# A change to a kernel

A Trainium2 kernel in raw Bass. Each change is traced through the code before it is run; then its result is given, and at the end why.

## The inputs

From the reference program:

~~~python
D_MODEL = 1024
BATCH = 1
SEQ = 256
DEPTH = 1
GRID_W = 64
MEM_LEN = 256
HG_HEADS = 8
HG_DIM = 128
HG_WIDTH = HG_HEADS * HG_DIM
HG_CHUNK = 64
NA_HEADS = 8
NA_DIM = 64
NA_WIDTH = NA_HEADS * NA_DIM
NA_KH = 8
NA_KW = 16
CA_HEADS = 4
CA_DIM = 128
CA_WIDTH = CA_HEADS * CA_DIM
N_BRANCH = 3
D_FF = 2816
CONV_W = 3
EPS = 1e-6
F_FLOOR = 1e-12
MASK_NEG = -1e30
IN_SIZES = (HG_WIDTH,) * 5 + (NA_WIDTH,) * 3 + (CA_WIDTH,) + (D_MODEL,) * N_BRANCH
IN_COLS = sum(IN_SIZES)
DEPTH_2 = 2
N_MIXERS = 2
N_RWKV_LAYERS = (DEPTH_2 + 1) // 2
N_GMLP_LAYERS = DEPTH_2 // 2
N_MEM = 256
RWKV_HEAD = 64
RWKV_HEADS = D_MODEL // RWKV_HEAD
LORA_DECAY = 64
LORA_AAA = 64
LORA_GATE = 160
GN_EPS = 64e-5
GMLP_CHUNK = 128
GMLP_WIDTH = 2 * D_MODEL
GMLP_GROUP_DIM = 128
GMLP_GROUPS = GMLP_WIDTH // GMLP_GROUP_DIM
XATTN_HEADS = 4
XATTN_HEAD_DIM = D_MODEL // XATTN_HEADS
RMS_EPS = 1e-6
_drawn_inputs = setup_inputs
def setup_inputs(seed=0):
    out = dict(first_inputs(seed))
    for name, value in second_inputs(seed + 1).items():
        if name != "x":
            out[name + "_2"] = value
    return out
def setup_inputs(seed=0):
    import zlib
    import numpy as np
    out = dict(_drawn_inputs(seed))
    spreads = {}
    factors = {'norm_mix': 3.487,
     'hg_gnorm': 4.847,
     'na_rpb': 3.557,
     'mem_norm': 8.0,
     'conv_b': 5.129,
     'mem_norm_2': 6.436,
     'xattn_norm_2': 8.0,
     'rwkv_w1_2': 4.467,
     'rwkv_w2_2': 4.595,
     'rwkv_k_k_2': 3.447,
     'rwkv_ln_b_2': 8.0,
     'gmlp_v_norm_2': 6.969,
     'ffn2_norm_2': 3.661,
     'gmlp_b_s_2': 2.883}
    for name, (base, spread) in spreads.items():
        noise = np.random.default_rng([zlib.crc32(name.encode()), seed]).standard_normal(out[name].shape)
        drawn = base * np.exp(spread * noise) if base else spread * noise
        out[name] = __import__('jax').numpy.asarray(drawn.astype(out[name].dtype))
    for name, factor in factors.items():
        out[name] = (out[name] * factor).astype(out[name].dtype)
    return out
~~~

## The kernel

This version passes the check below. Parts that the changes do not touch are left out, as marked.

~~~python
from contextlib import ExitStack
import numpy as np
import concourse.bass as bass
from concourse import mybir
F32 = mybir.dt.float32
F32R = mybir.dt.float32r
I32 = mybir.dt.int32
ALU = mybir.AluOpType
ACT = mybir.ActivationFunctionType
AX = mybir.AxisListType.X
P = 128
D = 1024
KT = D // P
T = 256
TB = T // P
FF = 2816
FIT = FF // 256
HT = FF // P
FP = KT * T
HG_H, HG_D = 8, 128
NA_H, NA_D, NA_COLS, NA_WIN = 8, 64, 64, 16
CA_H, CA_D = 4, 128
XA_H, XA_D = 4, 256
RW_H, RW_D, CH = 16, 64, 64
# ... lines 25 to 31 left out
LEVELS = (32, 16, 8, 4, 2, 1)
BANKS = 4
# ... lines 34 to 72 left out
SEG, BLK = {}, {}
_seg = _blk = 0
for _name, _banks, _blocks in SEGMENTS:
    SEG[_name], BLK[_name] = _seg, _blk
# ... lines 77 to 101 left out
class Half:
    def __init__(self, whole, part):
        self.whole, self.part = whole, part
    def __getitem__(self, at):
        rows, cols = at
        first, last = cols.start or 0, FP if cols.stop is None else cols.stop
# ... lines 108 to 126 left out
def build(nc, a):
    ctx = ExitStack()
    with ctx:
# ... lines 130 to 132 left out
        def both(name, pages=1):
            at = -(-nc.sbuf_base // 32) * 32
            plain = sb(name, [P, pages * FP])
# ... lines 136 to 150 left out
        t.page = [t.pages[:, i * FP:(i + 1) * FP] for i in range(N_PAGES)]
# ... lines 152 to 159 left out
        t.ps = ctx.enter_context(nc.psum_tensor("ps", [P, 8, 512], F32))
# ... lines 161 to 178 left out
def cst(t, name, rows=P):
# ... lines 180 to 182 left out
def par(t, name, i=0, n=1):
# ... lines 184 to 187 left out
def load_program(sp, a, t, s):
    def load(n, slot, first=False):
# ... lines 190 to 193 left out
    half = FP // 2
# ... lines 195 to 200 left out
    load(1, 1, first=True)
    sp.dma_start(t.x[:], a.x_t).then_inc(s["x_in"], 16)
    sp.dma_start(t.const[:, P:N_CONST], a.consts[:, P:N_CONST]).then_inc(s["consts_in"], 16)
    def bias(n):
        row, h = n // NA_H, n % NA_H
        part = slice(NA_COLS * (1 - row % 2), NA_COLS * (2 - row % 2))
        dst = t.page[14 + row // 2][part, :].rearrange("p (h r c) -> p h r c", h=NA_H, r=4)
# ... lines 208 to 223 left out
def tensor_program(pe, t, s):
    ps = t.ps
    def split_mm(out, w, act, start, stop, weights_move=False):
        for q, (x, y) in enumerate(((0, 0), (0, 1), (1, 0))):
            left, right = (act[y], w[x]) if weights_move else (w[x], act[y])
            mm = pe.matmul(out, left, right, start=start and q == 0, stop=stop and q == 2, skip_group_check=True)
        return mm
    def idle_products(bank, count, fresh=True):
# ... lines 232 to 240 left out
    def up_piece(n, bank, b, hf, act, name=None, at_=None):
        if hf == 0:
            bank_free(n)
        w = piece(b, hf) if at_ is None else piece(*at_)
        for kk in range(4):
            k = 4 * hf + kk
            operand_part(name, k)
            for j in range(2):
                cols = slice(kk * 256 + j * P, kk * 256 + (j + 1) * P)
                mm = split_mm(ps[:, bank, j * T:(j + 1) * T], [x[:, cols] for x in w],
                              [x[:, k * T:(k + 1) * T] for x in act],
                              start=hf == 0 and j == 0 and kk == 0, stop=k == KT - 1)
        mm.then_inc(s["piece_done"], 1)
    def token_piece(n, bank, b, hf, act, name=None):
# ... lines 255 to 279 left out
    def up_block(n, bank, b, act, name=None, between=lambda: None):
        for hf in range(2):
# ... lines 282 to 284 left out
    def wide_block(n, bank, b, name=None, between=lambda: None):
        bank_free(n + 1)
        for hf in range(2):
# ... lines 288 to 305 left out
    def token_block(n, bank, b, act, name=None):
        for hf in range(2):
            token_piece(n, bank, b, hf, act, name)
    def half_project(seg, act, first, count=2):
# ... lines 310 to 318 left out
    def project(seg, act, first=0, n=4, groups=1, token=False, name=None):
        n0, b0 = SEG[seg] + first, BLK[seg] + first
        body = token_block if token else up_block
        if groups > 1:
            with pe.Fori(0, groups) as i:
                for k in range(n):
                    body(i * n + (n0 + k), (n0 + k) % BANKS, At(i * n + (b0 + k), b0 + k), act)
            return
        for k in range(n):
            body(n0 + k, (n0 + k) % BANKS, b0 + k, act, None if k else name)
# ... lines 329 to 334 left out
        parts, bank = norm_partial(t, name), 6 if name == "mem2" else 4
# ... lines 336 to 345 left out
    def ffn(f, seg, name):
# ... lines 347 to 362 left out
        for bank in range(4, 8):
# ... lines 364 to 379 left out
        last = b + 3 * FIT - 1
# ... lines 381 to 434 left out
    def attention(head, between, ahead):
        def scores(heads):
            made = [(g, head(g)) for g in heads]
# ... lines 438 to 456 left out
        def mix(heads):
            made = [(g, head(g)) for g in heads]
            for g, a in made:
                if a.mix_ready:
                    pe.wait_ge(s["u_evac"], a.mix_ready)
# ... lines 462 to 486 left out
    half = FP // 2
# ... lines 488 to 500 left out
        a.rows = slice(0, P)
# ... lines 502 to 528 left out
        at_ = WOVEN + k // 2
# ... lines 530 to 538 left out
    def scores_free(i):
# ... lines 540 to 543 left out
        last = i - 4 if i < 16 else 2 * i - 19
        if last < 4:
            pe.wait_ge(s["hg_taken"], last + 1)
        else:
            pe.wait_ge(s["hg_kept"], last - 3)
    def step_scores(i):
        level, hh = HG_STEPS[i]
        keys, queries = hg_buf(t, i)
        if level == "same":
            pe.wait_ge(s["hg_ksum"], 1)
            pe.wait_ge(s["u_evac"], SEG["w_in"] + 12)
# ... lines 555 to 571 left out
        at_ = step_block(i)
# ... lines 573 to 612 left out
    for hf in range(2):
        w = piece(b, hf)
        for kk in range(4):
            k = 4 * hf + kk
            for bank, name, part in ((4, "rw_w", 0), (5, "rw_a", 0), (6, "rw_g", 1)):
                cols = slice(kk * 256 + part * P, kk * 256 + (part + 1) * P)
                mm = split_mm(ps[:, bank, 0:T], [x[:, cols] for x in w],
                              [x[:, k * T:(k + 1) * T] for x in mix_parts(t, name)], start=k == 0, stop=k == KT - 1)
        mm.then_inc(s["piece_done"], 1)
    w = piece(b + 1, 0)
    for k in range(KT):
        mm = split_mm(ps[:, 7, 0:T], [x[:, k * P:(k + 1) * P] for x in w],
                      [x[:, k * T:(k + 1) * T] for x in mix_parts(t, "rw_g")], start=k == 0, stop=k == KT - 1)
    mm.then_inc(s["piece_done"], 1)
    def read_block(k):
        n, b = SEG["rw_r"] + k, BLK["rw_r"] + 1 + k
        for hf in range(2):
            at_ = (BLK["rw_r"] + hf, 1 - hf) if k == 0 else (b, hf)
            up_piece(n, n % BANKS, b, hf, mix_parts(t, "rw_r"), None if k else "rw_r", at_)
# ... lines 632 to 661 left out
    project("mem2_v", mem2, n=1, token=True)
    for q in range(4):
        pe.wait_ge(s["rw_bonus_in"], q + 1)
        if q == 0:
            pe.wait_ge(s["lora_out"], 9)
        pe.matmul(ps[:, 4 + q, :], cst(t, "head_ones"), t.work[:, q * 512:(q + 1) * 512],
                  start=True, stop=True).then_inc(s["rw_bonus_sum"], 1)
    token_pair("mem2_v", mem2, 1)
    def turn_tokens(q):
# ... lines 671 to 698 stand in the diff
    rows = (slice(0, CH), slice(CH, P))
    def home(c, par):
        return rows[par if c % 2 else 1 - par]
    AR = t.pages[:, 3 * FP:11 * FP].rearrange("p (k n) -> p k n", k=2)
    def chunk_units(g):
        for u in range(4):
            for par, tok in enumerate(halves(2 * g + u // 2, u % 2)):
                for e in range(2):
                    yield u, par, tok, e
    def joint_matrices(g, left):
        bank = 4 * (g % 2) + 2
        for u, par, tok, e in chunk_units(g):
            made = ps[rows[par], bank + e, :].rearrange("p (k n) -> p k n", k=2)[:, :, u * CH:(u + 1) * CH]
# ... lines 712 to 728 stand in the diff
        pe.wait_ge(s["rw_plain"], reads_taken(g))
        joint_matrices(g, K).then_inc(s["rw_kp"], 1)
    def crossed():
        for u in range(4):
            for turn in range(2):
# ... lines 734 to 743 stand in the diff
        bank, y, inv = 4 * (g % 2) + 2, rw_product(t, g), rw_inverse(t, g)
        for u in range(4):
            for first in range(2):
                for turned in range(2):
                    for par, e in ((0, first), (1, 1 - first)):
                        across = rows[1 - par]
                        at_, x = (4 * e + u) * CH, e * 512 + 256 + u * CH
                        made, kept = y[across, at_:at_ + CH], inv[across, x:x + CH]
                        left, right = (made, kept) if turned else (kept, made)
                        mm = pe.matmul(ps[rows[par ^ turned], bank + turned, (4 * e + u) * CH:(4 * e + u + 1) * CH],
                                       left, right, start=True, stop=True)
        mm.then_inc(s["rw_z"], 1)
    def invert_last(g):
        bank, y, inv = 4 * (g % 2) + 2, rw_product(t, g), rw_inverse(t, g)
        for b in range(2):
            for e in range(2):
                for par in range(2):
                    for odd in range(2):
                        u, across = 2 * odd + b, rows[1 - par]
                        at_, x, out_ = (4 * e + u) * CH, e * 512 + 256 + u * CH, (2 * e + b) * CH
# ... lines 764 to 800 stand in the diff
    def used(b, c, e):
        at_ = b * D + scan_col(c, e)
        return slice(at_, at_ + CH)
    def rhs_at(n_, c):
        at_ = n_ * P + c % 4 // 2 * CH
        return slice(at_, at_ + CH)
    def value_part(n_, c, e, start):
        par, b = n_ % 2, n_ // 2
        return pe.matmul(ps[home(c, par), 2 * (c // 4) + e, rhs_at(n_, c)], unit(RW_M(t), c, e, b)[rows[par]],
# ... lines 810 to 828 left out
    def state_part(n_, p):
        par, b = n_ % 2, n_ // 2
        pe.wait_ge(s[f"rw_s{p}"], n_)
        for c in stream(p):
            tok = halves(c, b)[par]
            for e in range(2):
                mm = pe.matmul(ps[home(c, par), 2 * p + e, rhs_at(n_, c)], A[rows[e], tok],
# ... lines 836 to 838 left out
    def solve(n_, p):
        par, b = n_ % 2, n_ // 2
        pe.wait_ge(s[f"rw_rhs_sb{p}"], n_ + 1)
        for h in range(2):
            for e in range(2):
                for odd in range(2):
                    c = 4 * p + 2 * h + odd
                    at_, out_ = p * 256 + e * P + h * CH, 256 + (2 * e + h) * CH
                    mm = pe.matmul(ps[rows[par], 4 + 2 * p + odd, out_:out_ + CH], rw_turned(t, c, e, b)[home(c, par)],
# ... lines 848 to 851 left out
        par, b = n_ % 2, n_ // 2
# ... lines 853 to 860 left out
    def read(n_, c, e, left, right):
        key = (c // 2, e)
        at_ = c % 2 * T + n_ * CH
        mm = pe.matmul(ps[rows[e], c // 2, at_:at_ + CH], left, right, start=key not in begun, stop=False,
# ... lines 865 to 867 left out
    def read_tokens(half_, turn):
        for b in range(TB):
            for source, matrix in ((vt, RW_RK(t)), (usb, RW_RB(t))):
# ... lines 871 to 877 left out
    def read_state(n_):
        for c in range(KT):
            for e in range(2):
                mm = read(n_, c, e, rw_state(t, n_)[rows[e], c * CH:(c + 1) * CH],
                          R[rows[e], halves(c, n_ // 2)[n_ % 2]])
# ... lines 883 to 888 stand in the diff
        key_part(0, p)
    pe.wait_ge(s["rw_phase"], 1)
    value_parts(1).then_inc(s["rw_phase"], 1)
    for n_ in range(NCH):
        for p in range(2):
# ... lines 894 to 906 left out
        mm = read_state(n_)
# ... lines 908 to 923 left out
    project("rw_o", (t.page_r[10], t.page_r[7]), name="rw_o")
    def memory_heads(i):
        g0 = NA_H + CA_H + XA_H * i
        def scores(h):
            pe.wait_ge(s["u_evac"], SEG[f"xq{i}"] + h + 1)
# ... lines 929 to 934 left out
        def turn(h):
            pe.wait_ge(s["att_prob"], g0 + h + 1)
            if h >= 2:
                pe.wait_ge(s["att_turned_sb"], g0 + h - 1)
# ... lines 939 to 943 left out
        def mix(h):
            pe.wait_ge(s["att_turned_sb"], g0 + h + 1)
            if h >= 2:
                pe.wait_ge(s["att_low"], g0 + h - 1)
# ... lines 948 to 994 left out
    for first in range(0, 8, 2):
# ... lines 996 to 1036 left out
        mm = pe.matmul(ps[:, 4, 0:T], cst(t, "ones"), final_partial(t, q), start=q == 0, stop=q == 3)
# ... lines 1038 to 1040 left out
        self.number, self.first = number, first
# ... lines 1042 to 1054 left out
    page = HIDDEN_PAGES[min(f, 2)][k // 4]
    return t.page_r[page][:, k % 4 * 2 * T:(k % 4 + 1) * 2 * T]
def hidden_pair(t, f, st):
    page = HIDDEN_PAGES[min(f, 2)][st // 2]
    both = t.page_r[page][:, st % 2 * 4 * T:(st % 2 + 1) * 4 * T].rearrange("p (k a t) -> p k a t", a=2, t=T)
# ... lines 1060 to 1064 left out
def mix_parts(t, name):
    i = mix_slot(name)
    return t.page_r[10 + i], t.page_r[1 + i]
# ... lines 1068 to 1075 left out
HG_STEPS = [(level, hh) for level in ("same", 64, *LEVELS, 128) for hh in range(2)]
# ... lines 1077 to 1086 left out
def split_pair(t, first, second, m):
    base = t.pages[:, first:first + m]
    return bass.AP(tensor=base.tensor, offset=base.offset,
                   ap=[list(base.ap[0]), [2 * m, 512 // m], [second - first + m, 2], [1, m]])
def strided_pair(t, first, second):
    base = t.pages[:, first:first + 1]
    return bass.AP(tensor=base.tensor, offset=base.offset, ap=[list(base.ap[0]), [second - first, 2], [2, 512]])
# ... lines 1094 to 1113 left out
def memory_bank(i, kind, h):
    free = [(SEG[f"xo{i}"] + k) % BANKS for k in range(BANKS)]
    return {"score": (4, 5, free[0], free[1]), "turned": (6, free[2]) * 2, "out": (7, free[3]) * 2}[kind][h]
def att_turned(t, g):
    return t.page[13][:, 1024 + (g % 2) * 512:1024 + (g % 2 + 1) * 512]
def inv_at(g, lv):
    return lv * 2 + (g // 2 * 2 * (len(LEVELS) - 1) + g % 2)
# ... lines 1121 to 1124 left out
def kept_at(g, lv):
    return lv * 2 + (g // 2 * 2 * (len(LEVELS) - 2) + g % 2)
def unit(page, c, e, b):
    at = (c // 2 * 8 + e * 4 + c % 2 * 2 + b) * CH
    return page[:, at:at + CH]
def group(page, g):
    return page[:, g * 512:(g + 1) * 512]
# ... lines 1132 to 1140 stand in the diff
    return group(t.sq[:, :], g % 2)
# ... lines 1142 to 1148 stand in the diff
def rw_rhs(t):
    return t.page[9][:, 0:1024]
def rw_state(t, n):
    return t.page[11][:, (n - 1) * 512:n * 512]
def used_pairs(t, rows, b, p):
    at = b * D + p * 512
# ... lines 1155 to 1161 left out
def norm_table(t, s):
    x, h, seg = t.x[:, :], t.h[:, :], SEG
    low = Half(t.norm[:, :], 1)
    up = lambda n, f: (s["x_up"], 4 * f + 2, 2)
    rows = {
        "mem": (t.page[0], (s["mem_in"], 16, 0), ("mem_norm", 0), t.page[1]),
        "mix0": (x, (s["x_in"], 16, 0), ("norm_mix", 0), low),
        "ffn0": (x, (s["u_evac"], seg["w_out"] + 2, 2), ("norm_ffn", 0), h),
# ... lines 1170 to 1172 left out
        "x0": (x, (s["u_evac"], seg["rw_o"] + 2, 2), ("xattn_norm_2", 0), h),
        "ffn2": (x, (s["u_evac"], seg["xo0"] + 2, 2), ("ffn2_norm_2", 0), h),
        "ffn3": (x, (s["x_up"], 8 + 2, 2), ("ffn1_norm_2", 8), h),
        "mix2": (x, (s["x_up"], 12 + 2, 2), ("mix_norm_2", 8), low),
        "x1": (x, (s["u_evac"], seg["gm_o"] + 2, 2), ("xattn_norm_2", 8), h),
        "ffn4": (x, (s["u_evac"], seg["xo1"] + 2, 2), ("ffn2_norm_2", 8), h),
# ... lines 1179 to 1185 left out
def scalar_program(act, a, t, s):
    ps = t.ps
# ... lines 1188 to 1190 left out
    def high(b, halves=(0, 1)):
        b0 = block0(b) + AHEAD
        if isinstance(b, int) and b0 >= N_BLK:
            return
        b = b + AHEAD
        act.wait_ge(s["raw_in"][b0 % 2], (b0 // 2 + 1) * 16 if isinstance(b, int) else b * 8 + (16 - b0 % 2 * 8))
        for hf in halves:
            if not isinstance(b, int) or b0 >= 2:
                act.wait_ge(s["piece_done"], b * 2 + (hf - 3))
            f(t.wh[(2 * b0 + hf) % PIECE_SLOTS][:], t.raw[b0 % 2][:, hf * 1024:(hf + 1) * 1024],
              ACT.Copy).then_inc(s["high_done"], 1)
    def highs(seg, first=0, n=4):
        for k in range(n):
            high(BLK[seg] + first + k)
    def operand_high(name, src, dst, ready, width=512):
        for q in range(4):
            c = slice(q * width, (q + 1) * width)
            ready(q)
            f(dst[:, c], src[:, c], ACT.Copy).then_inc(s["op_high"], 1)
    def operand_quarter(name, src, dst, q, ready=None):
        c = slice(q * 512, (q + 1) * 512)
        act.wait_ge(s[ready or name], q + 1)
        f(dst[:, c], src[:, c], ACT.Copy).then_inc(s["op_high"], 1)
    def norm_squares(name, dst, halves=(0, 1)):
        i = NORM[name]
        src, (sem, first, step), _, _ = norms[name]
        if i:
            act.wait_ge(s["norm_part"], 2 * i)
        for hf in halves:
            act.wait_ge(sem, first + step * hf)
            c = slice(hf * 1024, (hf + 1) * 1024)
            f(dst[:, c], src[:, c], ACT.Square).then_inc(s["norm_sq"], 1)
    def log_root(dst, src, scale, col, var_read):
        f(dst, src, ACT.Ln, scale=scale, bias=t.stat[:, col:col + 1]).then_inc(s[var_read], 1)
# ... lines 1225 to 1233 left out
    def joint_root(name):
        log, inv, var, log2, std = fin_tiles(t)
# ... lines 1236 to 1238 left out
        f(log, ps[:, 4, 0:T], ACT.Ln, scale=1.0 / D, bias=eps).then_inc(s["fin_log"], 1)
        log_root(mem2_rstd(t), ps[:, 6, 0:T], 1.0 / D, COL_EPS, "norm_var")
        act.wait_ge(s["fin_log"], 1)
        f(inv, log, ACT.Exp, scale=-1.0).then_inc(s["fin_inv"], 1)
# ... lines 1243 to 1246 left out
        f(log2, var, ACT.Ln, scale=1.0 / D, bias=eps).then_inc(s["fin_log2"], 1)
# ... lines 1248 to 1255 left out
        src, (sem, first, step), gain, _ = norms[name]
# ... lines 1257 to 1271 left out
    def take(n, bank, b, dst, func=ACT.Copy):
        act.wait_ge(s["piece_done"], b * 2 + 2)
        src = ps[:, bank, :]
        if len(dst.shape) == 3:
            src = src.rearrange("p (b c) -> p b c", b=dst.shape[1])
        f(dst, src, func).then_inc(s["u_evac"], 1)
    def take_pair(n, b, page, col):
        act.wait_ge(s["piece_done"], 2 * b + 4)
        for tb in range(TB):
            f(page[:, tb * D + col:tb * D + col + 512], ps[:, (n + tb) % BANKS, :], ACT.Copy).then_inc(s["u_evac"], 1)
    def take_run(seg, page, first=0, n=4, func=ACT.Copy):
# ... lines 1283 to 1286 left out
    def take_groups(seg, page0, first, groups, func=ACT.Copy):
# ... lines 1288 to 1294 left out
    def take_tokens(seg, region, width, first=0, n=4, func=ACT.Copy):
        for k in range(n):
            high(BLK[seg] + first + k)
            dst = region.rearrange("p (b c) -> p b c", b=TB)[:, :, k * 256:(k + 1) * 256]
            take(SEG[seg] + first + k, (SEG[seg] + first + k) % BANKS, BLK[seg] + first + k, dst, func)
    def attention(scale, dst, between, ahead):
# ... lines 1301 to 1311 left out
        def turned(g):
# ... lines 1313 to 1315 left out
            to, made = (x.rearrange("p (n q) -> p n q", q=P) for x in (att_turned(t, g), ps[:, 6, :]))
            f(to, made[:, :, ::-1] if g < NA_H else made, ACT.Copy).then_inc(s["att_turned_sb"], 1)
        def out_high(g, heads):
            act.wait_ge(s["att_out"], g + heads)
            f(dst(g)[0], ps[:, 7, 0:T], ACT.Copy).then_inc(s["att_high"], heads)
# ... lines 1321 to 1340 left out
    for q in range(4):
# ... lines 1342 to 1347 left out
        if q == 1:
            act.wait_ge(s["first_in"], 16)
            f(t.wh[0][:], t.raw[0][:, 0:1024], ACT.Copy).then_inc(s["high_done"], 1)
# ... lines 1351 to 1390 left out
    for at_ in range(8):
# ... lines 1392 to 1397 left out
    for at_ in (12, 13):
# ... lines 1399 to 1407 left out
        page, k = (t.page[4], t.page[8], t.page[9], t.page[2])[at_ // 4 - 6], at_ % 4
# ... lines 1409 to 1433 left out
    def take_scores(i):
        level, hh = HG_STEPS[i]
# ... lines 1436 to 1449 left out
        else:
            for par, rows in enumerate(halves):
                dst = t.page[14][rows, hh * 1024:(hh + 1) * 1024].rearrange("p (n c) -> p n c", c=P)
# ... lines 1453 to 1457 left out
        for par, rows in enumerate(halves):
# ... lines 1459 to 1476 left out
        at_ = step_block(i)
# ... lines 1478 to 1521 left out
    def hidden_high(fi, st, k):
        act.wait_ge(s["hidden_made"], st + (fi * FIT + 1))
        f(hidden_parts(t, k)[0], t.work[:, k * 512:(k + 1) * 512], ACT.Copy).then_inc(s["hidden_high"], 1)
    def ffn(fi, seg, early, late, prev=None, end=lambda *step: None):
# ... lines 1526 to 1535 left out
        def two_steps(i, first=False):
            for k in range(2):
# ... lines 1538 to 1540 left out
                last = isinstance(i, int) and i == trips - 1
# ... lines 1542 to 1567 left out
        two_steps(0, first=True)
# ... lines 1569 to 1572 left out
    def conv_middle(st, tile, k, half):
        act.wait_ge(s["u_evac"], st * 2 + (SEG["ffn0"] + half + 1))
# ... lines 1575 to 1593 left out
    def swiglu(fi, seg, prev=None, first=3, then=None):
        n0, b = SEG[seg], BLK[seg]
        late_norm(seg, prev, range(first, 4))
        def crossed(dst, bank, b_):
            act.wait_ge(s["piece_done"], 2 * b_ + 2)
            f(dst.rearrange("p (n t) -> p n t", n=2), ps[:, bank:bank + 2, T:2 * T], ACT.Copy).then_inc(s["crossed"], 1)
        def hidden_high(st):
            act.wait_ge(s["hidden_made"], st + (fi * FIT + 1))
            f(hidden_pair(t, fi, st)[0], tiles(t.work[:, st % 2 * 512:(st % 2 + 1) * 512], 2),
              ACT.Copy).then_inc(s["hidden_high"], 1)
# ... lines 1604 to 1632 left out
    def blocks(seg, page, first, n=1):
        take_run(seg, page[:, first * 512:], first, n)
    def memory_values(first, n=2):
# ... lines 1636 to 1660 left out
    def take_read(k):
        n = SEG["rw_r"] + k
        act.wait_ge(s["piece_done"], 2 * (BLK["rw_r"] + 1 + k) + (1 if k == 0 else 2))
        f(t.page[7][:, k * 512:(k + 1) * 512], ps[:, n % BANKS, :], ACT.Copy).then_inc(s["u_evac"], 1)
# ... lines 1665 to 1683 left out
    f(t.page[3], t.page[3], ACT.Exp, scale=-RATE).then_inc(s["rw_exp"], 1)
    f(t.page[11], t.page[2], ACT.Exp, scale=RATE).then_inc(s["rw_exp"], 1)
    f(t.page[2], t.page[2], ACT.Exp, scale=-RATE).then_inc(s["rw_exp"], 1)
# ... lines 1687 to 1701 left out
    f(t.page[13][:, 0:1024].rearrange("p (a b) -> p a b", a=2), ps[:, 4:6, :], ACT.Copy)
    f(t.page[13][:, 1024:].rearrange("p (a b) -> p a b", a=2), ps[:, 6:8, :], ACT.Copy).then_inc(s["lora_out"], 1)
    mixed_high("rw_v")
    memory_values(1, 1)
    for q in range(4):
        c = slice(q * 512, (q + 1) * 512)
        act.wait_ge(s["rw_bonus_sum"], q + 1)
        f(t.page[0][:, c], ps[:, 4 + q, :], ACT.Copy).then_inc(s["rw_bonus_sb"], 1)
    highs("mem2_v", 1, 2)
    take_pair(SEG["mem2_v"] + 1, BLK["mem2_v"] + 1, t.page[15], 512)
    def take_turned(first, n):
        for q in range(first, first + n):
# ... lines 1714 to 1748 stand in the diff
            act.wait_ge(s["rw_rhs1"], n_)
        else:
            act.wait_ge(s["rw_phase"], 2)
        f(rw_rhs(t)[:, 256:512].rearrange("p (e n) -> p e n", e=2), ps[:, 2:4, n_ * P:(n_ + 1) * P],
          ACT.Copy, scale=-1.0).then_inc(s["rw_rhs_sb1"], 1)
        act.wait_ge(s["rw_u1"], n_ + 1)
        f(used_pairs(t, po, b, 1), made_pairs(t, po, 1), ACT.Copy).then_inc(s["rw_u_sb1"], 1)
# ... lines 1756 to 1771 left out
    def memory_heads(i):
        g0 = NA_H + CA_H + XA_H * i
        def exp(h):
            act.wait_ge(s["att_max"], g0 + h + 1)
# ... lines 1776 to 1780 left out
        def turned(h):
            act.wait_ge(s["att_turned"], g0 + h + 1)
            f(memory_turned(t, h), ps[:, memory_bank(i, "turned", h), :], ACT.Copy).then_inc(s["att_turned_sb"], 1)
        def out(h):
            act.wait_ge(s["att_out"], g0 + h + 1)
            f(memory_out(t, h)[0], ps[:, memory_bank(i, "out", h), :], ACT.Copy).then_inc(s["att_high"], 1)
# ... lines 1787 to 1789 left out
        turned(0)
        exp(2)
        turned(1)
        exp(3)
        out(0)
        turned(2)
        out(1)
        turned(3)
# ... lines 1798 to 1813 left out
    f(t.stat[:, 44:46], ps[:, 5, 0:TB], ACT.Ln, scale=1.0 / D, bias=t.stat[:, COL_EPS:COL_EPS + 1]).then_inc(s["gm_root"], 1)
# ... lines 1815 to 1817 left out
    def gate_gelu(k):
        c = slice(k * 512, (k + 1) * 512)
        act.wait_ge(s["u_evac"], (SEG["gm_u"] + k if k < 2 else SEG["gm_w"] + k - 2) + 1)
# ... lines 1821 to 1824 left out
    for k in range(4):
# ... lines 1826 to 1828 left out
        for b in range(TB):
            f(t.page[2 + b][:, c], ps[:, (n + b) % BANKS, :], ACT.Gelu_apprx_tanh,
              scale=t.stat[:, 44 + b:45 + b]).then_inc(s["u_evac"], 1)
        act.wait_ge(s["u_evac"], n + 2)
# ... lines 1833 to 1840 left out
    for q in range(4):
        c = slice(q * 512, (q + 1) * 512)
        f(t.page[3][:, c], t.page[3][:, c], ACT.Copy, scale=t.stat[:, 35:36]).then_inc(s["gm_vout1"], 1)
    def gated_high(q):
        page, c = q // 4, slice(q % 4 * 512, (q % 4 + 1) * 512)
        act.wait_ge(s["gm_mixed"], q + 1)
        f(t.page_r[10 + page][:, c], t.page[7 + page][:, c], ACT.Copy).then_inc(s["op_high"], 1)
    high(BLK["gm_w"])
    gate_gelu(2)
    for k, behind in enumerate(MIX_BEHIND):
# ... lines 1851 to 1864 left out
def vector_program(dve, t, s):
    ps = t.ps
    norms = norm_table(t, s)
    link = Link(dve, s["dve_chain"])
    ts, tt, stt = dve.tensor_scalar, dve.tensor_tensor, dve.scalar_tensor_tensor
    def low(b, halves=(0, 1)):
        b0 = block0(b) + AHEAD
        if isinstance(b, int) and b0 >= N_BLK:
            return
        b = b + AHEAD
        for hf in halves:
            i = (2 * b0 + hf) % PIECE_SLOTS
            dve.wait_ge(s["high_done"], b * 2 + (hf + 1))
            tt(t.wl[i][:], t.raw[b0 % 2][:, hf * 1024:(hf + 1) * 1024], t.wh[i][:].bitcast(F32),
               ALU.subtract).then_inc(s["low_done"], 1)
    def lows(seg, first=0, n=4):
        for k in range(n):
            low(BLK[seg] + first + k)
# ... lines 1883 to 1886 left out
    def operand_low(name, src, high, dst, width=512):
        for q in range(4):
            c = slice(q * width, (q + 1) * width)
            dve.wait_ge(s["op_high"], 4 * OPERAND[name] + q + 1)
            tt(dst[:, c], src[:, c], high[:, c].bitcast(F32), ALU.subtract).then_inc(s["op_low"], 1)
    def operand_quarter(name, src, high, dst, q):
        c = slice(q * 512, (q + 1) * 512)
        dve.wait_ge(s["op_high"], 4 * OPERAND[name] + q + 1)
        tt(dst[:, c], src[:, c], high[:, c].bitcast(F32), ALU.subtract).then_inc(s["op_low"], 1)
    def norm_parts(name, squares, halves=(0, 1)):
        parts = norm_partial(t, name)
        def made(ins, hf):
            if hf == 0:
                ins.then_inc(s["norm_part"], 1)
                return
            link(ins)
            tt(parts[:, 0:T], parts[:, 0:T], parts[:, T:2 * T], ALU.add).then_inc(s["norm_part"], 1)
        for hf in halves:
# ... lines 1905 to 1913 left out
    def norm_scale(name, rstd=None):
        src, _, gain, dst = norms[name]
# ... lines 1916 to 1948 left out
    def residual(seg, first=0, n=4, then=None):
        for k in range(first, first + n):
# ... lines 1951 to 1957 left out
            tt(t.x[:, c], ps[:, n_ % BANKS, :], t.x[:, c], ALU.add).then_inc(s["u_evac"], 1)
# ... lines 1959 to 1969 left out
    def attention(scale, dst, piece, behind):
        def pre(g):
            st = (g % 2) * 8
            blocks = lambda ap: ap.rearrange("p (b m) -> p b m", b=TB)
            src, drawn = blocks(ps[:, 4 + g % 2, :]), scale(g)
            dve.wait_ge(s["att_scores"], g + 1)
            if g < NA_H:
# ... lines 1977 to 1980 left out
                made, drawn = blocks(att_buf(t, g)), 1.0
# ... lines 1982 to 2088 left out
    def running_keys(d):
        dve.wait_ge(s["hg_log"], 2 * d + 2)
        dst = t.page[(7, 3)[d]]
# ... lines 2092 to 2120 left out
    def expo(i):
        level, hh = HG_STEPS[i]
        half = slice(hh * 1024, (hh + 1) * 1024)
# ... lines 2124 to 2172 left out
    def gated(m):
        seg, gate = (("na_o", 8), ("ca_o", 9))[m // 2]
        dve.wait_ge(s["att_gates"], m // 2 + 1)
        for k in (m % 2 * 2, m % 2 * 2 + 1):
# ... lines 2177 to 2179 left out
            dst = t.page[10] if seg == "na_o" else t.work
# ... lines 2181 to 2184 left out
    def decayed(i):
        half = slice(HG_STEPS[i][1] * 1024, (HG_STEPS[i][1] + 1) * 1024)
# ... lines 2187 to 2189 left out
    def keep(i):
        level, hh = HG_STEPS[i]
# ... lines 2192 to 2195 left out
        mask = folded(t, f"pair{level}").bitcast(I32)
# ... lines 2197 to 2208 left out
        at_ = step_block(i - 1)
# ... lines 2210 to 2256 left out
    def joint_norm(name):
        log, inv, var, log2, std = fin_tiles(t)
# ... lines 2259 to 2270 left out
    def ffn(fi, seg, early, step, links, prev=None, end=lambda st, k: None):
# ... lines 2272 to 2280 left out
        def two_steps(i):
            for k in range(2):
                r = b + 2 + 3 * k
                blk = [i * 6 + (r + j) if isinstance(i, int) else At(i * 6 + (r + j), r + j) for j in range(3)]
                last = isinstance(i, int) and i == trips - 1
# ... lines 2286 to 2319 left out
    def conv_scale(st, k, half):
        dve.wait_ge(s["piece_done"], 2 * BLK["ffn0"] + 2 + 2 * half if isinstance(st, int) and st == 0
                    else st * 6 + (2 * BLK["ffn0"] + 2 * half - 2 * ends(st)))
        scaled(t.page[13][:, k * 1024 + half * 512:k * 1024 + (half + 1) * 512],
               ps[:, (SEG["ffn0"] + 2 * k + half) % BANKS, :].rearrange("p (n t) -> p n t", n=2),
               2).then_inc(s["u_evac"], 1)
    def conv_taps(st, tile, k, half):
        dve.wait_ge(s["conv_mid"], st * 2 + (half + 1))
# ... lines 2328 to 2347 left out
    def swiglu(fi, seg, prev=None, then=None, after=lambda q: None):
        n0, b = SEG[seg], BLK[seg]
        late_norm(seg, prev)
        def whole(out, bank, done):
# ... lines 2352 to 2354 left out
            dve.sem_inc(s["u_evac"], 2)
        for st in range(FIT):
            k, done = st % 2, 2 * ((fi - 1) * FIT + st)
            gate = t.work[:, 1024 + k * 512:1536 + k * 512]
            made = t.page[13][:, k * 512:(k + 1) * 512]
            plain = t.work[:, k * 512:(k + 1) * 512]
# ... lines 2361 to 2374 left out
            tt(plain, made, gate, ALU.mult).then_inc(s["hidden_made"], 1)
# ... lines 2376 to 2378 left out
            tt(low_, tiles(plain, 2), high_.bitcast(F32), ALU.subtract).then_inc(s["hidden_ready"], 1)
        d = b + 2 * FIT
        def x_quarter(q):
            dve.wait_ge(s["piece_done"], 2 * d + quarter_pieces(q))
            c = slice(q * 512, (q + 1) * 512)
            made, x = ps[:, down_bank(q):down_bank(q) + 2, :], tiles(t.x[:, c], 2)
            link(stt(x, made[:, :, 0:T], 0.5, x, ALU.mult, ALU.add))
            stt(x, made[:, :, T:2 * T], 0.5, x, ALU.mult, ALU.add).then_inc(s["x_up"], 1)
# ... lines 2387 to 2413 left out
    def mixed(name):
        high_, low_ = mix_parts(t, name)
        plain = t.page[1 + mix_slot(name)]
# ... lines 2417 to 2440 left out
    dve.wait_ge(s["u_evac"], SEG["rw_k"] + 4)
# ... lines 2442 to 2455 left out
    tt(t.page[3], t.page[2], t.page[11], ALU.subtract).then_inc(s["rw_cum"], 1)
# ... lines 2457 to 2459 left out
    for half in range(2):
        for k in range(4):
            c = slice((4 * half + k) * T, (4 * half + k + 1) * T)
            ins = ts(spare[:, k * T:(k + 1) * T], t.page[12][:, c], 1.0, par(t, "rwkv_k_a_2", 4 * half + k),
                     ALU.subtract, ALU.mult)
        link(ins)
        for k in range(4):
            c = slice((4 * half + k) * T, (4 * half + k + 1) * T)
# ... lines 2468 to 2484 left out
    dve.wait_ge(s["u_evac"], SEG["rw_r"] + 4)
# ... lines 2486 to 2491 left out
    mixed("rw_v")
    lows("mem2_v", 0, 1)
    link(tt(t.page[4], t.page[4], t.page[12], ALU.mult))
    tt(t.page[4], t.page[4], t.page[11], ALU.mult)
    lows("mem2_v", 1, 1)
    tt(t.page[11], t.page[8], t.page[11], ALU.mult)
    dve.tensor_copy(t.pc[:, :].rearrange("p (a b) -> p a b", b=1),
# ... lines 2499 to 2505 stand in the diff
        return ps[:, bank:bank + 2, j * 256:(j + 1) * 256].rearrange("p e (n j) -> p e n j", j=CH)
    def mask(name):
        return folded(t, name).unsqueeze(1).unsqueeze(1).broadcast_to([P, 2, 4, CH])
    def inverse_parts(g):
        return rw_inverse(t, g).rearrange("p (e k n j) -> p e k n j", e=2, k=2, j=CH)
    def first_inverse(g):
        dve.wait_ge(s["rw_lx"], g + 1)
# ... lines 2513 to 2520 stand in the diff
        turned = inverse_parts(g)[:, :, 1]
        dve.wait_ge(s["rw_lx_read"], 2 * g + 2)
# ... lines 2523 to 2531 stand in the diff
                made_ = lambda k: ps[:, 4 * (g % 2) + 2 + k, :].rearrange("p (e n) -> p e n", e=2)
                dve.wait_ge(s["rw_z"], inv_at(g, lv) + 1)
                tt(kept, kept, made_(0), ALU.subtract).then_inc(s["rw_z_sb"], 1)
# ... lines 2535 to 2541 stand in the diff
            tt(t.page[0], t.page[0], t.page[9], ALU.mult)
    def new_state(n_, p):
        cols = slice(p * 256, (p + 1) * 256)
        blocks = lambda ap: ap.rearrange("p (c i) -> p c i", i=CH)
        out, gained = rw_state(t, n_ + 1)[:, cols], ps[:, 5 + 2 * p, 0:256]
# ... lines 2547 to 2550 left out
        tt(blocks(out), blocks(out if n_ else gained), pc, ALU.mult).then_inc(s[f"rw_s{p}"], 1)
# ... lines 2552 to 2586 left out
    def memory_heads(i, query):
        g0 = NA_H + CA_H + XA_H * i
        def top(h):
            st = memory_stat(h)
            dve.wait_ge(s["att_scores"], g0 + h + 1)
# ... lines 2592 to 2594 left out
        def probs(h):
            st, buf = memory_stat(h), memory_probs(t, h)
            dve.wait_ge(s["att_exp"], g0 + h + 1)
# ... lines 2598 to 2602 left out
        def low_out(h):
            high_, low_ = memory_out(t, h)
            dve.wait_ge(s["att_high"], g0 + h + 1)
            tt(low_, ps[:, memory_bank(i, "out", h), :], high_.bitcast(F32), ALU.subtract).then_inc(s["att_low"], 1)
# ... lines 2607 to 2618 left out
    def memory_attention(i, then, prev=None):
# ... lines 2620 to 2622 left out
        def query(k):
# ... lines 2624 to 2626 left out
            scaled(t.page[0][:, k * 512:(k + 1) * 512],
                   ps[:, (SEG[f"xq{i}"] + k) % BANKS, :].rearrange("p (n t) -> p n t", n=2),
                   2).then_inc(s["u_evac"], 1)
# ... lines 2630 to 2639 left out
    def gate_half(k):
        n, b = (SEG["gm_u"] + k, BLK["gm_u"] + k) if k < 2 else (SEG["gm_w"] + k - 2, BLK["gm_w"] + k - 2)
        dve.wait_ge(s["piece_done"], 2 * b + 2)
        scaled(t.pages[:, k * 512:(k + 1) * 512],
               ps[:, n % BANKS, :].rearrange("p (n t) -> p n t", n=2), 2).then_inc(s["u_evac"], 1)
# ... lines 2645 to 2660 left out
        page = q // 4
# ... lines 2662 to 2678 left out
    for k, behind in enumerate(MIX_BEHIND):
# ... lines 2680 to 2684 left out
    for q in range(4):
# ... lines 2686 to 2690 left out
        tt(t.x[:, c], ps[:, (SEG["gm_o"] + q) % BANKS, :], t.x[:, c], ALU.add).then_inc(s["u_evac"], 1)
# ... lines 2692 to 2700 left out
def pool_program(pool, t, s):
# ... lines 2702 to 2715 left out
    def mask(name):
        return folded(t, name).unsqueeze(1).broadcast_to([P, 8, CH])
    def masked(page, g, name, ready):
        pool.wait_ge(s["rw_plain"], ready)
        matrix = wide(group(page, g))
        pool.tensor_tensor(matrix, matrix, mask(name), ALU.mult).then_inc(s["rw_masked"], 1)
    pairs = range(0, KT // 2, 2)
    for g0 in pairs:
        for lv in range(len(LEVELS) - 1):
            for g in (g0, g0 + 1):
                if lv == 0:
                    pool.wait_ge(s["rw_lt"], g + 1)
                else:
                    pool.wait_ge(s["rw_y"], inv_at(g, lv - 1) + 1)
# ... lines 2730 to 2734 left out
    for g0 in pairs:
# ... lines 2736 to 2776 left out
def ffn_blocks(up, down, gated=True):
# ... lines 2778 to 2782 left out
    blocks = [a[0], b[0]]
# ... lines 2784 to 2787 left out
def weight_stream(i):
# ... lines 2789 to 2819 left out
    blocks = []
# ... lines 2821 to 2855 left out
~~~

## The check

Each version is built for the chip and then run in the instruction-level simulator with its race detector on. The run must end, and the outputs must be finite and agree with the reference within bounds. A version can fail by a data race, a semaphore race, a deadlock, NaN or inf, wrong values, a read of memory that it has not written, or a refusal by the build. The simulator fills memory that was never written with NaN and refuses most reads of bytes that still belong to an earlier tile.

## Change 1, to the kernel above

~~~diff
--- before.py
+++ after.py
@@ -671,28 +671,27 @@
         src = (t.page[4], t.page[11], t.page[9])[q // 4]
         b, c0 = q % 4 // 2, q % 2 * 4
         if q == 0:
-            pe.wait_ge(s["rw_dec"], 1)
-        if q == 8:
             pe.wait_ge(s["u_evac"], SEG["rw_v"] + 4)
             pe.wait_ge(s["rw_centre"], 1)
-        if q < 4:
-            pe.wait_ge(s["rw_bonus_sb"], q + 1)
-        else:
-            pe.wait_ge(s["rw_t_sb"], q - 3)
+        if q >= 2:
+            pe.wait_ge(s["rw_t_sb"], q - 1)
         for c in range(4):
-            made = ps[:, 4 + q % 4, c * P:(c + 1) * P]
+            made = ps[:, 4 + q % 2, c * P:(c + 1) * P]
             tokens = src[:, (c0 + c) * T + b * P:(c0 + c) * T + (b + 1) * P]
             if q >= 8:
                 mm = pe.matmul(made, tokens, t.centre[:], start=True, stop=True)
             else:
                 mm = pe.transpose(made, tokens, cst(t, "ident"))
         mm.then_inc(s["rw_t"], 1)
-    project("rw_v", mix_parts(t, "rw_v"), n=2, name="rw_v")
-    for q in range(8):
-        turn_tokens(q)
-    project("rw_v", mix_parts(t, "rw_v"), first=2, n=2)
-    for q in range(8, 12):
-        turn_tokens(q)
+    def value_piece(k, hf):
+        if hf == 0 and k < 2:
+            pe.wait_ge(s["rw_bonus_sb"], 4)
+        elif hf == 0:
+            pe.wait_ge(s["u_evac"], SEG["rw_v"] + k - 1)
+        up_piece(SEG["rw_v"] + k, value_bank(k), BLK["rw_v"] + k, hf, mix_parts(t, "rw_v"), None if k else "rw_v")
+    for k in range(2):
+        for hf in range(2):
+            value_piece(k, hf)
     A, B, K, R = t.page[3], t.page[4], t.page[11], t.page[7]
     def halves(c, b):
         return [slice(c * T + (2 * b + par) * CH, c * T + (2 * b + par + 1) * CH) for par in range(2)]
@@ -712,17 +711,19 @@
             mm = pe.matmul(made, left[rows[e], tok], AR[rows[e], :, tok], start=True, stop=True)
         return mm
     def lower_matrices(g):
-        if g == 1:
-            pe.wait_ge(s["rw_t_sb"], 12)
+        if g == 0:
+            pe.wait_ge(s["rw_dec"], 1)
+            pe.wait_ge(s["u_evac"], SEG["rw_v"])
         if g >= 2:
             pe.wait_ge(s["rw_zt_sb"], inv_at(g - 2, len(LEVELS) - 2) + 1)
         joint_matrices(g, B).then_inc(s["rw_lx"], 1)
     def inverse_matrices(g):
-        bank = 4 * (g % 2)
+        if g % 2:
+            pe.wait_ge(s["rw_lx_read"], 2 * g)
         for turned, (left, right) in enumerate(((A, B), (B, A))):
             for u, par, tok, e in chunk_units(g):
                 at_ = (4 * turned + u) * CH
-                mm = pe.matmul(ps[rows[par ^ turned], bank + e, at_:at_ + CH], left[rows[e], tok], right[rows[e], tok],
+                mm = pe.matmul(ps[rows[par ^ turned], e, at_:at_ + CH], left[rows[e], tok], right[rows[e], tok],
                                start=True, stop=True)
         mm.then_inc(s["rw_ab"], 1)
     def key_matrices(g):
@@ -734,10 +735,10 @@
                 for par in range(2):
                     yield u, par, par ^ turn
     def invert_y(g):
-        bank, level, inv = 4 * (g % 2), rw_level(t, g), rw_inverse(t, g)
+        level, inv = rw_level(t, g), rw_inverse(t, g)
         for u, par, e in crossed():
-            at_, x = (4 * e + u) * CH, e * 512 + u * CH
-            mm = pe.matmul(ps[rows[1 - par], bank + e, u * CH:(u + 1) * CH], level[rows[par], at_:at_ + CH],
+            at_, x, out_ = (4 * e + u) * CH, e * 512 + u * CH, (4 * (g % 2) + u) * CH
+            mm = pe.matmul(ps[rows[1 - par], e, out_:out_ + CH], level[rows[par], at_:at_ + CH],
                            inv[rows[par], x:x + CH], start=True, stop=True)
         mm.then_inc(s["rw_y"], 1)
     def invert_z(g):
@@ -764,37 +765,54 @@
                         mm = pe.matmul(ps[home(odd, par), bank + odd, out_:out_ + CH], y[across, at_:at_ + CH],
                                        inv[across, x:x + CH], start=True, stop=True)
         mm.then_inc(s["rw_z"], 1)
-    def first_level(g0):
+    def first_level(g0, fill):
         for g in (g0, g0 + 1):
             key_matrices(g)
+            pe.wait_ge(s["rw_lx_read"], 2 * g0 + 3 + g % 2)
             pe.wait_ge(s["rw_xx"], g + 1)
             pe.wait_ge(s["rw_lm"], inv_at(g, 0) + 1)
             invert_y(g)
+        fill()
         for g in (g0, g0 + 1):
             pe.wait_ge(s["rw_xt"], g + 1)
             pe.wait_ge(s["rw_plain"], keys_taken(g))
             pe.wait_ge(s["rw_y_sb"], inv_at(g, 0) + 1)
             invert_z(g)
-    def next_level(g0, before, lv, second=invert_z):
+    def next_level(g0, before, lv, second=invert_z, fill=lambda: None):
         for g in (g0, g0 + 1):
             pe.wait_ge(s["rw_z_sb"], kept_at(g, before) + 1)
             pe.wait_ge(s["rw_lm"], inv_at(g, lv) + 1)
             pe.sem_inc(s["rw_pass"], 1)
             invert_y(g)
+        fill()
         for g in (g0, g0 + 1):
             pe.wait_ge(s["rw_zt_sb"], inv_at(g, before) + 1)
             pe.wait_ge(s["rw_y_sb"], inv_at(g, lv) + 1)
             pe.sem_inc(s["rw_pass"], 1)
             second(g)
     last = len(LEVELS) - 2
-    for g in range(0, KT // 2, 2):
-        for g_ in (g, g + 1):
-            lower_matrices(g_)
-            inverse_matrices(g_)
-        first_level(g)
-        with pe.Fori(0, last - 1) as i:
-            next_level(g, i, i + 1)
-        next_level(g, last - 1, last, invert_last)
+    def turns(*qs):
+        for q in qs:
+            turn_tokens(q)
+    def begin_pair(g0, behind):
+        lower_matrices(g0)
+        behind[0]()
+        inverse_matrices(g0)
+        behind[1]()
+        lower_matrices(g0 + 1)
+        behind[2]()
+        inverse_matrices(g0 + 1)
+        behind[3]()
+    begin_pair(0, (lambda: None, lambda: value_piece(2, 0), lambda: value_piece(2, 1), lambda: value_piece(3, 0)))
+    first_level(0, lambda: value_piece(3, 1))
+    with pe.Fori(0, last - 1) as i:
+        next_level(0, i, i + 1)
+    next_level(0, last - 1, last, invert_last)
+    begin_pair(2, (lambda: turns(0, 1), lambda: turns(2, 3), lambda: turns(4, 5), lambda: turns(6, 7)))
+    first_level(2, lambda: turns(8, 9))
+    with pe.Fori(0, last - 1) as i:
+        next_level(2, i, i + 1)
+    next_level(2, last - 1, last, invert_last, lambda: turns(10, 11))
     vt, bt, kt_, usb = t.page[1], t.page[5], t.page[6], t.page[4]
     def token_cols(b, c, e):
         return slice(b * D + c * P + e * RW_D, b * D + c * P + (e + 1) * RW_D)
@@ -883,6 +901,7 @@
         return mm
     pe.wait_ge(s["rw_masked"], KT // 2)
     pe.wait_ge(s["rw_zt_sb"], inv_at(2, last) + 1)
+    pe.wait_ge(s["rw_t_sb"], 12)
     value_parts(0).then_inc(s["rw_phase"], 1)
     pe.wait_ge(s["rw_zt_sb"], inv_at(3, last) + 1)
     for p in range(2):
@@ -1132,9 +1151,11 @@
 def RW_M(t):
     return t.page[8]
 def RW_RB(t):
-    return t.page[10]
+    return t.h
 def RW_RK(t):
     return t.page[2]
+def value_bank(k):
+    return 4 + k % 2
 def rw_lower(t, g):
     return group(t.work[:, :], g)
 def rw_level(t, g):
@@ -1142,7 +1163,7 @@
 def rw_product(t, g):
     return group(t.sq[:, :], 2 + g % 2)
 def rw_inverse(t, g):
-    return (t.page[12], t.h)[g // 2][:, g % 2 * 1024:(g % 2 + 1) * 1024]
+    return (t.page[12], t.page[10])[g // 2][:, g % 2 * 1024:(g % 2 + 1) * 1024]
 def rw_turned(t, c, e, b):
     at = e * 512 + 256 + (c % 2 * 2 + b) * CH
     return rw_inverse(t, c // 2)[:, at:at + CH]
@@ -1714,35 +1735,61 @@
             dst = (t.page[5], t.page[6], t.page[1])[q // 4]
             b, half = q % 4 // 2, q % 2
             act.wait_ge(s["rw_t"], q + 1)
-            f(dst[:, b * D + half * 512:b * D + (half + 1) * 512], ps[:, 4 + q % 4, :], ACT.Copy).then_inc(s["rw_t_sb"], 1)
-    blocks("rw_v", t.page[9], 0, 2)
-    take_turned(0, 8)
-    blocks("rw_v", t.page[9], 2)
-    high(BLK["rw_v"] + 3, (0,))
-    take(SEG["rw_v"] + 3, (SEG["rw_v"] + 3) % BANKS, BLK["rw_v"] + 3, t.page[9][:, 1536:])
-    high(BLK["rw_v"] + 3, (1,))
-    take_turned(8, 4)
+            f(dst[:, b * D + half * 512:b * D + (half + 1) * 512], ps[:, 4 + q % 2, :], ACT.Copy).then_inc(s["rw_t_sb"], 1)
+    def take_values(k):
+        take(SEG["rw_v"] + k, value_bank(k), BLK["rw_v"] + k, t.page[9][:, k * 512:(k + 1) * 512])
+    for k in range(2):
+        high(BLK["rw_v"] + k)
+        take_values(k)
     def plain(made, g, bank, col, page):
         act.wait_ge(s[made], g + 1)
         f(group(page, g).rearrange("p (e n) -> p e n", e=2), ps[:, bank:bank + 2, col:col + 256],
           ACT.Copy).then_inc(s["rw_plain"], 1)
-    for g0 in range(0, KT // 2, 2):
-        for g in (g0, g0 + 1):
-            plain("rw_lt", g, 4 * (g % 2) + 2, 256, RW_RB(t))
-        for g in (g0, g0 + 1):
-            plain("rw_kp", g, 4 * (g % 2) + 2, 0, RW_M(t))
-            plain("rw_kp", g, 4 * (g % 2) + 2, 256, RW_RK(t))
-        for lv in range(len(LEVELS) - 2):
+    def lower_plain(g):
+        plain("rw_lt", g, 4 * (g % 2) + 2, 256, RW_RB(t))
+    def key_plain(g):
+        plain("rw_kp", g, 4 * (g % 2) + 2, 0, RW_M(t))
+        plain("rw_kp", g, 4 * (g % 2) + 2, 256, RW_RK(t))
+    def take_product(g, lv):
+        at_ = g % 2 * 256
+        act.wait_ge(s["rw_y"], inv_at(g, lv) + 1)
+        f(rw_product(t, g).rearrange("p (e n) -> p e n", e=2), ps[:, 0:2, at_:at_ + 256],
+          ACT.Copy).then_inc(s["rw_y_sb"], 1)
+    def take_levels(g0):
+        for lv in range(1, len(LEVELS) - 2):
             for g in (g0, g0 + 1):
-                bank = 4 * (g % 2)
-                act.wait_ge(s["rw_y"], inv_at(g, lv) + 1)
-                f(rw_product(t, g).rearrange("p (e n) -> p e n", e=2), ps[:, bank:bank + 2, 0:256],
-                  ACT.Copy).then_inc(s["rw_y_sb"], 1)
+                take_product(g, lv)
+    def take_last(g0):
         for g in (g0, g0 + 1):
             bank = 4 * (g % 2) + 2
             act.wait_ge(s["rw_z"], inv_at(g, len(LEVELS) - 2) + 1)
             f(rw_inverse(t, g).rearrange("p (e k c n) -> p k c e n", e=2, k=2, c=2)[:, 1],
               ps[:, bank:bank + 2, 0:256].rearrange("p c (e n) -> p c e n", e=2), ACT.Copy).then_inc(s["rw_zt_sb"], 1)
+    lower_plain(0)
+    high(BLK["rw_v"] + 2, (0,))
+    lower_plain(1)
+    high(BLK["rw_v"] + 2, (1,))
+    take_values(2)
+    high(BLK["rw_v"] + 3, (0,))
+    for g in range(2):
+        key_plain(g)
+        take_product(g, 0)
+    high(BLK["rw_v"] + 3, (1,))
+    take_values(3)
+    take_levels(0)
+    take_last(0)
+    take_turned(0, 2)
+    lower_plain(2)
+    take_turned(2, 2)
+    lower_plain(3)
+    take_turned(4, 4)
+    for g in range(2, 4):
+        key_plain(g)
+        take_product(g, 0)
+    take_turned(8, 2)
+    take_levels(2)
+    take_turned(10, 2)
+    take_last(2)
     for n_ in range(NCH):
         b, po = n_ // 2, slice(CH * (n_ % 2), CH * (n_ % 2 + 1))
         if n_:
@@ -2499,7 +2546,7 @@
                     t.page[2].rearrange("p (a b) -> p a b", b=CH)[:, :, CH - 1:CH])
     tt(t.page[7], t.page[7], t.page[2], ALU.mult).then_inc(s["rw_dec"], 1)
     lows("mem2_v", 2, 1)
-    lows("rw_v")
+    lows("rw_v", 0, 1)
     def view(ap):
         return ap.rearrange("p (e n j) -> p e n j", e=2, j=CH)
     def made(bank, j):
@@ -2513,8 +2560,8 @@
         tt(view(rw_lower(t, g)), made(4 * (g % 2) + 2, 0), mask("strict"), ALU.mult).then_inc(s["rw_lt"], 1)
         plain, turned = (inverse_parts(g)[:, :, k] for k in range(2))
         dve.wait_ge(s["rw_ab"], g + 1)
-        tt(plain, made(4 * (g % 2), 0), mask("lower1"), ALU.mult).then_inc(s["rw_lx_read"], 1)
-        tt(turned, made(4 * (g % 2), 1), mask("upper1"), ALU.mult).then_inc(s["rw_lx_read"], 1)
+        tt(plain, made(0, 0), mask("lower1"), ALU.mult).then_inc(s["rw_lx_read"], 1)
+        tt(turned, made(0, 1), mask("upper1"), ALU.mult).then_inc(s["rw_lx_read"], 1)
         dve.wait_ge(s["rw_lx_read"], 2 * g + 1)
         tt(plain, mask("diag"), plain, ALU.subtract).then_inc(s["rw_xx"], 1)
     def first_turned(g):
@@ -2523,9 +2570,14 @@
         tt(turned, mask("diag"), turned, ALU.subtract).then_inc(s["rw_xt"], 1)
     for g0 in range(0, KT // 2, 2):
         first_inverse(g0)
+        if g0 == 0:
+            low(BLK["rw_v"] + 1)
         first_inverse(g0 + 1)
         first_turned(g0)
         first_turned(g0 + 1)
+        if g0 == 0:
+            low(BLK["rw_v"] + 2)
+        low(BLK["rw_v"] + 3, (g0 // 2,))
         for lv in range(len(LEVELS) - 2):
             for g in (g0, g0 + 1):
                 kept, turned = (rw_inverse(t, g).rearrange("p (e n) -> p e n", e=2)[:, :, c:c + 256] for c in (0, 256))
@@ -2535,7 +2587,7 @@
                 tt(turned, turned, made_(1), ALU.subtract).then_inc(s["rw_zt_sb"], 1)
         for g in (g0, g0 + 1):
             dve.wait_ge(s["rw_y"], inv_at(g, len(LEVELS) - 2) + 1)
-            tt(view(rw_product(t, g)), mask("diag"), made(4 * (g % 2), 0), ALU.subtract).then_inc(s["rw_y_sb"], 1)
+            tt(view(rw_product(t, g)), mask("diag"), made(0, g % 2), ALU.subtract).then_inc(s["rw_y_sb"], 1)
         if g0 == 0:
             dve.wait_ge(s["rw_bonus_sb"], 4)
             dve.wait_ge(s["u_evac"], SEG["rw_v"] + 4)
~~~

### Trace

1. Hunks, in order.
- `turn_tokens`: drops `rw_dec` and `rw_bonus_sb` waits; q==0 waits `u_evac >= SEG["rw_v"]+4` and `rw_centre`; q>=2 waits `rw_t_sb >= q-1`; bank `4 + q % 2`. New `value_piece` in `value_bank(k)` = 4 or 5; k=0,1 issued at once.
- `lower_matrices`: g==0 waits `rw_dec`, `u_evac >= SEG["rw_v"]`; the `rw_t_sb >= 12` wait goes. `inverse_matrices` writes banks 0,1; odd g waits `rw_lx_read >= 2g`.
- `invert_y`: banks 0,1, columns `(4*(g%2)+u)*CH`.
- `first_level`, `next_level`: `fill`, a new `rw_lx_read` wait; `begin_pair` weaves value pieces and turns.
- PE waits `rw_t_sb >= 12` before `value_parts(0)`.
- `RW_RB` becomes `t.h`; second `rw_inverse` becomes `page[10]`.
- ACT: takes follow the new banks, reordered.
- DVE: `lows("rw_v", 0, 1)`; `made(0, k)`; remaining `low` calls woven in; `made(0, g % 2)`.

2. Banks 0,1 now hold both groups of a pair. Writers: `invert_y(g)` writes `ps[rows[1 - par], e, out_:out_ + CH]` with e in {0,1}, par in {0,1}, so banks 0 and 1 on all 128 partitions. Group 0 uses columns 0..255, group 1 columns 256..511. Reader: ACT `take_product(g, lv)` reads `ps[:, 0:2, at_:at_ + 256]` after `rw_y >= inv_at(g, lv)+1`. Before the change these were banks 0,1 for even g and 4,5 for odd g, so the two groups never shared a bank.

3. Level 0, pair 0. `invert_y(0)` raises `rw_y` to 1 (`inv_at(0,0)` = 0). ACT's order: `key_plain(0)`, `take_product(0,0)`, `key_plain(1)`, `take_product(1,0)`. Is PE's `invert_y(1)` ordered after `take_product(0,0)`? The PE waits between the two `invert_y` calls:
- `key_matrices(1)`: `rw_plain >= reads_taken(1)`. `rw_plain` increments in ACT order: `lower_plain(0)` 1, `lower_plain(1)` 2, `key_plain(0)` 3,4, `key_plain(1)` 5,6. `reads_taken` is left out. Values 5 and 6 come from copies that wait `rw_kp >= 2`, which `key_matrices(1)` itself makes, so any value that does not hang is at most 4, reached before `take_product(0,0)` on ACT.
- `rw_lx_read >= 4`, `rw_xx >= 2`: both from DVE `first_inverse(1)`, which does not wait on `rw_y_sb`.
- `rw_lm >= 2`: from the pool loop, whose printed waits at lv 0 are `rw_lt >= g+1`. The pool's increment lines are left out.
None of these carries `rw_y_sb`. The first PE wait on it is in the second loop, after `fill()`. So ACT reads banks 0,1 columns 0..255 while PE may write banks 0,1 columns 256..511 on the same quadrants.

4. Is a different column range enough? The Trainium skill, page PSUM — Partial Sum Buffer, states that two engines on one bank and quadrant collide even at disjoint columns, that colliding reads get wrong data, and that guarding must go by bank and quadrant, not by address. The pair in step 3 is such a conflict.

5. Middle and last levels. For lv=1, g0=0: `invert_y(0)` waits `rw_z_sb >= kept_at(0,0)+1` = 1, `rw_lm >= inv_at(0,1)+1` = 3, and raises `rw_y` to 3. `invert_y(1)` then waits `rw_z_sb >= 2`, `rw_lm >= 4`. `rw_z_sb` 2 follows `invert_z(1)` of level 0. Pool's wait for g=1, lv=1 is `rw_y >= inv_at(1,0)+1` = 2. Neither follows `take_product(0,1)`, which starts at `rw_y >= 3`. Here `invert_y(1)` comes directly behind `invert_y(0)`, so the overlap in time is likely. At lv=4 the reader is DVE, `made(0, g % 2)`, with the same gap. The reverse case is open too: `invert_y(0)` at lv waits `rw_z_sb` of g=0; `invert_z(0)` of the level before waited `rw_y_sb >= inv_at(0,before)+1` only. PE did wait `rw_y_sb >= inv_at(1,before)+1` before `second(1)`, earlier in its own stream, which closes that direction.

6. `inverse_matrices` on banks 0,1. It fills columns 0..511 of both. g=1 waits `rw_lx_read >= 2`, both reads of group 0. `invert_y(0)` waits `rw_lx_read >= 3`: the read of `made(0,0)` (columns 0..255) for group 1 is done, but the fourth read, `made(0, 1)` on columns 256..511 of the same banks, need not be. `invert_y(0)` also waits `rw_xx >= 1` and `rw_lm >= 1`, both from group 0. This is a second bank conflict, PE against DVE, met before step 3's.

7. Banks 4,5. `value_piece(0,0)` waits `rw_bonus_sb >= 4`, the end of the bonus reads of banks 4..7. k=2 waits `u_evac >= SEG+1` (take of k=0, bank 4); k=3 waits `SEG+2` (bank 5). `turn_tokens(0)` waits `SEG+4`; q>=2 waits the copy of q-2, the same bank. Inversions use only banks 0..3, 6, 7. These reuses are ordered. `lower_matrices(0)` on banks 2,3 waits `u_evac >= SEG["rw_v"]`, all earlier evacuations. `bank_free(n)` is left out.

8. SBUF moves. `page[10]` as `rw_inverse(2..3)` is first written by DVE `first_inverse(2)` after `rw_ab >= 3`. `mix_parts` reads `page_r[10+i]`, `page_r[1+i]`; the last such PE read, `value_piece(3,1)`, is before `inverse_matrices(2)` in PE order, and matmuls complete in program order per the Trainium skill, page TensorE: Matmul & The Clock Gate. `page[1]` is written by `take_turned(8, 2)` after `rw_t >= 9`, later still. `t.h` is written by `lower_plain(g)` before pool and PE reads under `rw_plain`; its earlier reader is left out. Turns read `page[4]`, `page[11]` after the `rw_dec` wait in `lower_matrices(0)`. `usb` overwrites `page[4]` after `rw_t_sb >= 12`. Turns 8..11 read `page[9]`, later reused by `rw_rhs` behind `rw_phase`.

9. Deadlock test, with B = `BLK["rw_v"]`; `AHEAD` is left out. DVE: `low(B)`, `first_inverse(0)`, `low(B+1)` needs ACT `high(B+1)`, issued before `take_values(1)`, which needs only pieces of k=1. `low(B+2)` needs both halves of `high(B+2)`, placed around `lower_plain(1)`, which needs `rw_lt >= 2` from `first_inverse(1)`, earlier on DVE. `high(b,hf)` waits `piece_done >= 2(b+AHEAD)+hf-3`; with AHEAD 2, as the old `high(B+3,(0,))`/take order suggests, `high(B+2,(0,))` needs piece (2,0), issued before `lower_matrices(1)`, and `high(B+3,(1,))` needs piece (3,1), the fill after `invert_y(1)`. ACT has done `take_product(1,0)` by then with nothing pending on PE. Block B+3's weights come from `low(B+1)`. Pair 2: `turns(2,3)` needs `take_turned(0,2)`; `lower_plain(2)` needs `rw_lt >= 3` from DVE's `first_inverse(2)`, which waits `rw_lx >= 3` from `lower_matrices(2)`, already issued; `turns(4,5)` needs `take_turned(2,2)`, placed before `lower_plain(3)`; `take_turned(10,2)` precedes `take_last(2)`. No cycle appears in the printed lines.

10. Weighing. No hang, unwritten read or illegal operand shows. The byte ranges in steps 3, 5 and 6 are disjoint, but the accesses share banks 0,1 and quadrants with no semaphore between them, at every level of both pairs. The missing order holds on every schedule. The earliest is `invert_y(0)` against DVE's `made(0, 1)` read, then `invert_y(1)` against `take_product(0, 0)`. The `3 + g % 2` wait guards by address only. The forecast is a data race by PSUM bank conflict.

Verdict before the run: it fails with a data race (chance of passing: 30 in 100).

### Result

The version failed with a data race.

~~~text
PsumBankConflict: PSUM bank conflict (core 0): PE WRITE(ps) and the earlier DVE READ(ps) both use PSUM bank 0, partitions 64-95, and nothing orders them: the earlier instruction is DVE instruction #994 and engine PE is only synchronized with DVE instructions through #993.
Prior Instruction I-19076 : DVE TensorTensor out=[dt.float32@pages_set+25856:[[32768, 128], [512, 2], [1, 256]]] in=[dt.float32@ps_set+256:[[4096, 128], [512, 2], [1, 256]], dt.float32@const_set+1280:[[1856, 128], [0, 2], [0, 4], [1, 64]]] op=AluOpType.mult  update:S[rw_lx_read]++1
Current Instruction I-6835 :  PE Matmult wait:S[rw_lm]>=1 out=[dt.float32@ps_set+262144:[[4096, 64], [1, 64]]] in=[dt.float32@pages_set+24576:[[32768, 64], [1, 64]], dt.float32@norm_set+2048:[[4096, 64], [1, 64]]] start_tensor_calc=True stop_tensor_calc=True tile_size=(64, 64) tile_position=(0, 64) 
~~~

## Trying a fix

Step 6 found it: DVE #994 is group 1's `made(0, 1)` read, the fourth `rw_lx_read`, while `invert_y(0)`, PE's `rw_lm>=1` matmul, waits for three. The repair needs four, and one bank per group, against the same slip in steps 3 and 5.

~~~diff
--- before.py
+++ after.py
@@ -738,6 +738,6 @@
         level, inv = rw_level(t, g), rw_inverse(t, g)
         for u, par, e in crossed():
-            at_, x, out_ = (4 * e + u) * CH, e * 512 + u * CH, (4 * (g % 2) + u) * CH
-            mm = pe.matmul(ps[rows[1 - par], e, out_:out_ + CH], level[rows[par], at_:at_ + CH],
+            at_, x = (4 * e + u) * CH, e * 512 + u * CH
+            mm = pe.matmul(ps[rows[1 - par], g % 2, at_:at_ + CH], level[rows[par], at_:at_ + CH],
                            inv[rows[par], x:x + CH], start=True, stop=True)
         mm.then_inc(s["rw_y"], 1)
@@ -769,5 +769,5 @@
         for g in (g0, g0 + 1):
             key_matrices(g)
-            pe.wait_ge(s["rw_lx_read"], 2 * g0 + 3 + g % 2)
+            pe.wait_ge(s["rw_lx_read"], 2 * g0 + 4)
             pe.wait_ge(s["rw_xx"], g + 1)
             pe.wait_ge(s["rw_lm"], inv_at(g, 0) + 1)
@@ -1752,8 +1752,6 @@
         plain("rw_kp", g, 4 * (g % 2) + 2, 256, RW_RK(t))
     def take_product(g, lv):
-        at_ = g % 2 * 256
         act.wait_ge(s["rw_y"], inv_at(g, lv) + 1)
-        f(rw_product(t, g).rearrange("p (e n) -> p e n", e=2), ps[:, 0:2, at_:at_ + 256],
-          ACT.Copy).then_inc(s["rw_y_sb"], 1)
+        f(rw_product(t, g), ps[:, g % 2, :], ACT.Copy).then_inc(s["rw_y_sb"], 1)
     def take_levels(g0):
         for lv in range(1, len(LEVELS) - 2):
@@ -2588,5 +2586,5 @@
         for g in (g0, g0 + 1):
             dve.wait_ge(s["rw_y"], inv_at(g, len(LEVELS) - 2) + 1)
-            tt(view(rw_product(t, g)), mask("diag"), made(0, g % 2), ALU.subtract).then_inc(s["rw_y_sb"], 1)
+            tt(view(rw_product(t, g)), mask("diag"), view(ps[:, g % 2, :]), ALU.subtract).then_inc(s["rw_y_sb"], 1)
         if g0 == 0:
             dve.wait_ge(s["rw_bonus_sb"], 4)
~~~

Four counts cover both groups' reads of banks 0 and 1; DVE reaches them without `invert_y`. Eight 64-column products fill one 512-column bank, so each group's product owns bank `g % 2`, and its own `rw_y_sb` wait guards reuse at the next level. Source rows still fix the output rows, so no two row tiles share a quadrant. The main remaining risk is a hidden fault around `t.h` or `page[10]`, whose other users are partly left out. Chance of passing: 83 in 100.

The patched version passed the check.

The pass confirms that the four edits together order the reads and writes of banks 0 and 1; no hunk was run alone, and the patched version was not run on a chip. It cures the fault: banks 4 and 5 stay free for value pieces and turns. It gives up the chance for `invert_y(0)` to start during group 1's last masked read. The feared fault around `t.h` or `page[10]` did not appear.

## Why change 1 failed

The rule comes from the Trainium skill, page PSUM — Partial Sum Buffer: two engines must be ordered per bank and quadrant, even on disjoint columns. Before the change, group 1's reads were in banks 4,5, and `rw_xx >= g + 1` put each `invert_y(g)` behind both reads of its own group.

A chip would be harmed when the two overlap in time: the page reports `PSUM_COLLISION` and wrong data for colliding reads.

The trace in hindsight. The forecast was right. Step 6 found the reported pair, and step 10 ranked it first and blamed the `3 + g % 2` wait. Step 5's "The reverse case is open too" is false: `rw_y_sb >= inv_at(1, before) + 1` closes it, as the step then says. Step 10's "at every level of both pairs" overreaches for step 6's pair, which arises only in `first_level`, once per pair. Steps 3 and 5 describe a conflict that the failing run stopped short of, so no run showed it alone; the patched version removes it by giving each group its own bank. Step 3 rested on left-out `reads_taken` and pool increments, steps 7 and 8 on left-out `bank_free` and `t.h` readers, step 9 on a guessed `AHEAD` of 2.

To carry over. When a change packs two groups' PSUM results into the same banks at different columns, check that any two engines' accesses to one bank and quadrant are ordered, one way or the other, and not only those on the same columns. Where a PE write must come after another engine's reads, count the semaphore value up to the last read of that bank and quadrant.
